# A change to a kernel

A Trainium2 kernel in Tile. Each change is traced through the code before it is run; then its result is given, and at the end why.

## The inputs

From the reference program:

~~~python
D_MODEL = 1024
BATCH = 1
SEQ = 512
DEPTH = 1
CTX_LEN = 256
GRID_W = 64
MIX_WIDTH = 2 * D_MODEL
SSD_DINNER = MIX_WIDTH // 2
SSD_HEADDIM = 64
SSD_HEADS = SSD_DINNER // SSD_HEADDIM
SSD_GROUPS = 2
SSD_STATE = 64
SSD_CHUNK = 128
SSD_CONV_CH = SSD_DINNER + 2 * SSD_GROUPS * SSD_STATE
GDN_WIDTH = MIX_WIDTH - SSD_DINNER
GDN_HEADDIM = 128
GDN_HEADS = GDN_WIDTH // GDN_HEADDIM
GDN_CHUNK = 64
GDN_CONV_CH = 3 * GDN_WIDTH
CONV_K = 5
N_DIR = 2
D_FF = 4 * D_MODEL
EPS = 1e-6
IN_SIZES = (SSD_DINNER, SSD_CONV_CH, N_DIR * SSD_HEADS, GDN_CONV_CH, GDN_WIDTH, N_DIR * GDN_HEADS, N_DIR * GDN_HEADS)
IN_DIM = sum(IN_SIZES)
kernel_name = 'hybrid_ssd_gdn_dit_block'
_first_inputs = setup_inputs
_narrow_inputs = setup_inputs
~~~

The reference program's inputs, by name, type and shape:

~~~text
x: float32 [1, 512, 1024]
c: float32 [1, 1024]
ctx: float32 [1, 256, 1024]
c_ctx: float32 [1024]
w_mod: float32 [1, 1024, 6144]
b_mod: float32 [1, 6144]
norm1_g: float32 [1, 1024]
w_in: float32 [1, 1024, 6464]
ssd_conv_w: float32 [1, 5, 1280]
ssd_conv_b: float32 [1, 1280]
ssd_dt_bias: float32 [1, 2, 16]
ssd_A_log: float32 [1, 2, 16]
ssd_D: float32 [1, 16]
ssd_norm_g: float32 [1, 1024]
gdn_conv_w: float32 [1, 5, 3072]
gdn_dt_bias: float32 [1, 2, 8]
gdn_A_log: float32 [1, 2, 8]
gdn_norm_g: float32 [1, 128]
w_out: float32 [1, 2048, 1024]
norm2_g: float32 [1, 1024]
w_mlp1: float32 [1, 1024, 4096]
w_mlp2: float32 [1, 4096, 1024]
final_g: float32 [1024]
~~~

## The kernel

This version passes the check below. Parts that the changes do not touch are left out, as marked.

~~~python
from contextlib import ExitStack
import concourse.bass as bass
import concourse.tile as tile
from concourse import mybir
from concourse.masks import make_identity
from concourse._compat import with_exitstack
F32 = mybir.dt.float32
F32R = mybir.dt.float32r
AF = mybir.ActivationFunctionType
ALU = mybir.AluOpType
PSUM = bass.MemoryType.PSUM
DRAM = bass.MemoryType.DRAM
P = 128
DM = 1024
KB = DM // P
LAT = 512
CTX = 256
TOK = LAT + CTX
NCH = TOK // P
NLC = LAT // P
ROW = 64
FF = 4096
EPS = 1e-6
NEG = -1.0e30
C_Z, C_X, C_B, C_C, C_DT, C_Q, C_K, C_V, C_G, C_A, C_BE = (
    0, 1024, 2048, 2176, 2304, 2336, 3360, 4384, 5408, 6432, 6448)
FWD = [4, 5, 0, 1, 2, 3]
BWD = [5, 4, 3, 2, 1, 0]
# ... lines 29 to 34 left out
):
    nc = tc.nc
    ACT, DVE, POOL, PE, SP = nc.scalar, nc.vector, nc.gpsimd, nc.tensor, nc.sync
    if dbg is None:
        dbg = lambda name, ap: None
    def pool(name, bufs=1, side=None, space=None, rw=None):
        kw = {}
        if side:
            kw["side"] = side
        if space:
            kw["space"] = space
        if rw:
            kw["reuse_waits"] = rw
        st = ctx.enter_context(ExitStack())
        return st.enter_context(tc.tile_pool(name=name, bufs=bufs, **kw)), st.close
    def mm(o, lhsT, rhs, start=True, stop=True):
        PE.matmul(o, lhsT=lhsT, rhs=rhs, start=start, stop=stop)
    def tr(o, i, n=P):
        PE.transpose(o, i, ident[:n, :n])
    def act(o, i, f, **kw):
        ACT.activation(out=o, in_=i, func=f, **kw)
    def cast(o, i):
        act(o, i, AF.Copy)
    def stt(o, a, s, b, op0, op1, eng=None):
        (eng or DVE).scalar_tensor_tensor(out=o, in0=a, scalar=s, in1=b, op0=op0, op1=op1)
    def tt(o, a, b, op, eng=None):
        (eng or DVE).tensor_tensor(out=o, in0=a, in1=b, op=op)
    def ts(o, a, s1, op0, s2=None, op1=None):
        kw = {} if op1 is None else {"op1": op1}
        DVE.tensor_scalar(out=o, in0=a, scalar1=s1, scalar2=s2, op0=op0, **kw)
    def vcopy(o, i):
        DVE.tensor_copy(out=o, in_=i)
    def recip(o, i):
        DVE.reciprocal(out=o, in_=i)
    def dma(o, i):
        SP.dma_start(out=o, in_=i)
    def bcast(ap, shape):
        return ap.to_broadcast(shape)
# ... lines 73 to 75 left out
    cp, _ = pool("const")
    wp, _ = pool("wpipe")
    dp, _ = pool("dram", space=DRAM)
# ... lines 79 to 82 left out
    def mxt(shape, name, pl=None, tag="mx"):
        return (pl or mx).tile(shape, F32, tag=tag, name=name)
    ident = cp.tile([P, P], F32, name="ident")
    make_identity(nc, ident)
    triU = cp.tile([P, P], F32, name="triU")
    triL = cp.tile([P, P], F32, name="triL")
    ones = cp.tile([P, P], F32, name="ones")
    onesg = cp.tile([P, P], F32, name="onesg")
    epst = cp.tile([P, 2], F32, name="epst")
# ... lines 92 to 95 left out
    for t_, pat, cm_ in ((triU, 1, -1), (triL, -1, 1)):
        POOL.memset(t_, 1.0)
        POOL.affine_select(out=t_, in_=t_, pattern=[[pat, P]], compare_op=ALU.is_ge, fill=0.0, base=0, channel_multiplier=cm_)
    POOL.memset(ones, 1.0)
    POOL.memset(onesg, 1.0 / 512)
    rowsD = dp.tile([64, TOK], F32, name="rowsD")
    yD = [dp.tile([2, P, LAT], F32, name=f"yD{kp}") for kp in range(8)]
    xcD = dp.tile([8, P, LAT], F32, name="xcD")
    rsD = dp.tile([2, LAT], F32, name="rsD")
    gD = dp.tile([4, DM], F32, name="gD")
    zD = dp.tile([8, P, LAT], F32, name="zD")
    kvD = dp.tile([8, 3, P, TOK], F32, name="kvD")
    qgD = dp.tile([8, 2, P, LAT], F32, name="qgD")
    mD = dp.tile([8, P, 2, LAT], F32, name="mD")
    invF = dp.tile([4, 2, P, 12 * P], F32, name="invF")
    blkD = dp.tile([4, 48, 1024], F32, name="blkD")
    invD = dp.tile([4, 2, 2, 48, 1024], F32, name="invD")
    sbD = dp.tile([4, P, TOK], F32, name="sbD")
    xkD = dp.tile([8, P, NCH, P], F32, name="xkD")
    vcol = cp.tile([P, 99], F32, name="vcol")
    scw = cp.tile([P, 50], F32, name="scw")
    gcw = cp.tile([P, 120], F32, name="gcw")
    hcb = cp.tile([P, 10], F32, name="hcb")
    sil = cp.tile([P, 2, KB], F32, name="sil")
    modc = cp.tile([P, 16, 2], F32, name="modc")
    Gc = cp.tile([P, KB, 2], F32, name="Gc")
    dcol = cp.tile([P, 8], F32, name="dcol")
    hggt = cp.tile([P, 1], F32, name="hggt")
    hgg = hggt[:, 0:1]
    hH = hp.tile([P, KB, TOK], F32R, name="hH")
    hL = hp.tile([P, KB, TOK], F32R, name="hL")
    V_B, V_N1, V_N2, V_SG, V_GG, V_CB = 0, 48, 56, 64, 72, 73
    class Weights:
        def __init__(self, order):
            self.order, self.st, self.hl = order, {}, {}
        def load(self, i):
            if i >= len(self.order) or i in self.st:
                return
            src, name = self.order[i]
            st = wp.tile([P, 1024], F32, tag="st", bufs=2, name=f"st_{name}")
            if callable(src):
                src(st)
            else:
                n = src.shape[1]
                dma(st.rearrange("p (k n) -> p k n", n=n), src.rearrange("(k p) n -> p k n", p=P))
            self.st[i] = st
        def split(self, i, half, leng=None):
            if i >= len(self.order):
                return
            self.load(i)
            name = self.order[i][1]
            if half == 0:
                self.hl[i] = (wp.tile([P, 1024], F32R, tag="wH", bufs=2, name=f"wH_{name}"),
                              wp.tile([P, 1024], F32R, tag="wL", bufs=2, name=f"wL_{name}"))
            H, L = self.hl[i]
            c_ = slice(512 * half, 512 * half + 512)
            cast(H[:, c_], self.st[i][:, c_])
            tt(L[:, c_], self.st[i][:, c_], H[:, c_].bitcast(F32), ALU.subtract, leng or POOL)
    def small_src(st):
        v = st.rearrange("p (k n) -> p k n", n=P)
        POOL.memset(st, 0.0)
        wv = w_in2.rearrange("(k p) n -> p k n", p=P)
        for d in range(2):
            dma(v[:, :, 32 * d:32 * d + 16], wv[:, :, C_DT + 16 * d:C_DT + 16 * d + 16])
            dma(v[:, :, 32 * d + 16:32 * d + 24], wv[:, :, C_A + 8 * d:C_A + 8 * d + 8])
        dma(v[:, :, 64:80], wv[:, :, C_BE:C_BE + 16])
    def wcols(c0):
        return w_in2[:, c0:c0 + P]
    s0, close_s0 = pool("stage0")
    wm = {i: s0.tile([P, KB, 512], F32, tag="wm", bufs=3, name=f"wm{i}") for i in (0, 2, 1, 3)}
    xs = s0.tile([P, 4, DM], F32, name="xs")
    cs = s0.tile([P, 2, DM], F32, name="cs")
    vrow = s0.tile([P, P], F32, name="vrow")
    crow = s0.tile([50, P], F32, name="crow")
    grow = s0.tile([120, P], F32, name="grow")
# ... lines 171 to 187 left out
    for hh in range(2):
# ... lines 189 to 198 left out
    chalf = s0.tile([P, 16], F32, name="chalf")
    cth0 = s0.tile([P, 16], F32, name="cth0")
# ... lines 201 to 203 left out
    ss0 = s0.tile([P, 6], F32, name="ss0")
    rs0 = s0.tile([P, 6], F32, name="rs0")
    junk = s0.tile([P, DM], F32, name="junk")
    xT = s0.tile([P, KB, TOK], F32, name="xT")
    src6 = [xs[:, i, :] for i in range(4)] + [cs[:, i, :] for i in range(2)]
    def xnorm():
        for i in range(6):
            act(junk, src6[i], AF.Square, accum_out=ss0[:, i:i + 1])
        act(rs0, ss0, AF.Sqrt, scale=1.0 / DM, bias=eps_c)
        recip(rs0, rs0)
        for i in range(6):
            ts(src6[i], src6[i], rs0[:, i:i + 1], ALU.mult)
    def xtrans(k):
        pa = mxt([P, LAT], f"xtp{k}", m0)
        pb = mxt([P, CTX], f"xtq{k}", m0)
        for i in range(4):
            tr(pa[:, i * P:(i + 1) * P], xs[:, i, k * P:(k + 1) * P])
        for i in range(2):
            tr(pb[:, i * P:(i + 1) * P], cs[:, i, k * P:(k + 1) * P])
        cast(xT[:, k, 0:LAT], pa)
        vcopy(xT[:, k, LAT:], pb)
    def hmod(k):
        for (a, b, s) in ((0, LAT, 0), (LAT, TOK, 1)):
            ts(xT[:, k, a:b], xT[:, k, a:b], Gc[:, k, s:s + 1], ALU.mult, modc[:, k, s:s + 1], ALU.add)
        cast(hH[:, k, :], xT[:, k, :])
        tt(hL[:, k, :], xT[:, k, :], hH[:, k, :].bitcast(F32), ALU.subtract)
    def modrow(j):
        mp = mxt([2, 512], f"mp{j}", m0)
        for k in range(KB):
            mm(mp, sil[:, :, k], wm[j][:, k, :], k == 0, k == KB - 1)
        mrow = s0.tile([2, 512], F32, tag="mrow", bufs=2, name=f"mrow{j}")
        cast(mrow, mp)
        return mrow
    def modcol(j, mrow):
        mt = mxt([P, 4, 2], f"mt{j}", m0)
        for q in range(4):
            tr(mt[:, q, :], mrow[:, q * P:(q + 1) * P], 2)
        tt(modc[:, 4 * j:4 * j + 4, :], mt, bcast(vcol[:, V_B + 4 * j:V_B + 4 * j + 4].unsqueeze(2), [P, 4, 2]), ALU.add)
        if j >= 2:
            q0 = 4 * (j - 2)
            stt(Gc[:, q0:q0 + 4, :], modc[:, 8 + q0:12 + q0, :], 1.0,
                bcast(vcol[:, V_N1 + q0:V_N1 + q0 + 4].unsqueeze(2), [P, 4, 2]), ALU.add, ALU.mult)
# ... lines 246 to 263 left out
    sm = cp.tile([P, 4], F32, name="sm")
# ... lines 265 to 274 left out
    gcol = cp.tile([P, NCH, 64], F32, name="gcol")
    bc = cp.tile([P, NCH, 64], F32, name="bc")
    wst = cp.tile([P, NCH, 64], F32, name="wst")
    dec = cp.tile([P, NCH, 64], F32, name="dec")
    eg = cp.tile([P, NCH, 64], F32, name="eg")
    dcat = cp.tile([P, 5, 16], F32, name="dcat")
    r2 = cp.tile([P, 8, NCH], F32, name="r2")
    nr2 = cp.tile([P, 8, NCH], F32, name="nr2")
    nrin = cp.tile([P, 8, NCH], F32, name="nrin")
    nber = cp.tile([P, 8, 2, NCH], F32, name="nber")
    rowsV = rowsD.rearrange("(d h) t -> h d t", d=2)
    cv, close_cv = pool("conv", side="right", rw="tile")
    items = [("sm", small_src, True)]
    def item(n_, i):
        c0 = {"k": C_K, "v": C_V, "q": C_Q, "g": C_G, "x": C_X, "z": C_Z}[n_]
        items.append((f"{n_}{i}", wcols(c0 + P * i), n_ in "kvx"))
# ... lines 291 to 301 left out
    W = Weights([(src, name) for name, src, _ in items])
    posts = {}
    pos = [0]
# ... lines 305 to 308 left out
    def proj():
        i = pos[0]
        pos[0] += 1
        name, _, cx = items[i]
        W.split(i + 1, 0)
        W.split(i + 1, 1)
        W.load(i + 2)
        H, L = W.hl.pop(i)
        Hv = H.rearrange("p (k n) -> p k n", n=P)
        Lv = L.rearrange("p (k n) -> p k n", n=P)
        pl = pj.tile([P, LAT], F32, tag="pl", bufs=2, name=f"pl_{name}")
        pc = pj.tile([P, CTX], F32, tag="pc", bufs=1, name=f"pc_{name}") if cx else None
        for ps, a, b in ((pl, 0, LAT), (pc, LAT, TOK)):
            if ps is not None:
                for k in range(KB):
                    for m, (w_, h_) in enumerate(((Hv, hH), (Hv, hL), (Lv, hH))):
                        mm(ps, w_[:, k, :], h_[:, k, a:b], k == 0 and m == 0, k == KB - 1 and m == 2)
        posts[name if name == "sm" else name[0]](name, pl, pc)
    def upto(name):
        while pos[0] < len(items):
            last = items[pos[0]][0] == name
            proj()
            if last:
                break
    def conv(pl, pc, wc, bcol, outl, outc, name):
        y = cv.tile([P, TOK], F32, tag="cy", bufs=2, name=f"cy_{name}")
        th = cv.tile([P, TOK], F32, tag="cth", bufs=1, name=f"cth_{name}")
        kw = dict(scale=wc(2))
        if bcol is not None:
            kw["bias"] = bcol
        parts = [(pl, 0, LAT, outl, ROW)]
        if pc is not None:
            parts.append((pc, LAT, TOK, outc, CTX))
        for (ps, a, b, oo, rw) in parts:
            act(y[:, a:b], ps, AF.Identity, **kw)
            xv = ps.rearrange("p (r w) -> p r w", w=rw)
            yv = y[:, a:b].rearrange("p (r w) -> p r w", w=rw)
            for t in (0, 1, 3, 4):
                d = t - 2
                lo, hi = max(0, -d), rw - max(0, d)
                stt(yv[:, :, lo:hi], xv[:, :, lo + d:hi + d], wc(t), yv[:, :, lo:hi], ALU.mult, ALU.add)
            act(th[:, a:b], y[:, a:b], AF.Tanh)
            stt(oo, th[:, a:b], 1.0, y[:, a:b], ALU.add, ALU.mult)
    swc = lambda t: (lambda i: scw[:, 10 * i + t:10 * i + t + 1])
    gwc = lambda t: (lambda i: gcw[:, 24 * i + t:24 * i + t + 1])
    def split6(t0, t1, n):
        return t0[:, n * P:(n + 1) * P] if n < NLC else t1[:, (n - NLC) * P:(n - NLC + 1) * P]
    def chunks(ap):
        return ap.rearrange("p (n j) -> p n j", j=P)
    def post_sm(name, pl, pc):
        R = 80
        T = {n_: cv.tile([R, TOK], F32, tag=tg, bufs=2, name=n_)
# ... lines 361 to 379 left out
        gT = cv.tile([P, NCH, 64], F32, tag="w2", bufs=2, name="gT")
        lT = cv.tile([P, NCH, R], F32, tag="w2", bufs=2, name="lT")
# ... lines 382 to 412 left out
        for s in range(1, 5):
            vcopy(dcat[0:64, s, :], dec[0:64, FWD[s], 0:16])
            vcopy(dcat[64:128, s, :], dec[64:128, BWD[s], 32:48])
    def tokmajor(src, name):
        t0 = mxt([P, LAT], f"{name}t0")
        t1 = mxt([P, CTX], f"{name}t1")
        for n in range(NCH):
            tr(split6(t0, t1, n), src[:, n * P:(n + 1) * P])
        return t0, t1
    box_bc = {}
    def post_B(name, pl, pc):
        BT = cv.tile([P, TOK], F32, tag="BT", bufs=1, name="BT")
        box_bc["B"] = BT
        conv(pl, pc, swc(8), hcb[:, 8:9], BT[:, 0:LAT], BT[:, LAT:], "B")
        Bt_ = cv.tile([P, NCH, P], F32, tag="tokm", bufs=2, name="Btok")
        t0, t1 = tokmajor(BT, "B")
        cast(Bt_[:, 0:NLC, :], chunks(t0))
        vcopy(Bt_[:, NLC:, :], chunks(t1))
        dma(sbD[0], Bt_.rearrange("p n j -> p (n j)"))
    def post_C(name, pl, pc):
        CT = cv.tile([P, LAT], F32, tag="w2", bufs=2, name="CT")
        conv(pl, None, swc(9), hcb[:, 9:10], CT, None, "C")
        for g in range(2):
            q = slice(64 * g, 64 * g + 64)
            sp_ = mxt([P, NLC, P], f"Sp{g}")
            for n in range(NLC):
                mm(sp_[:, n, :], box_bc["B"][q, n * P:(n + 1) * P], CT[q, n * P:(n + 1) * P])
            ss = cv.tile([P, LAT], F32, tag="w2", bufs=2, name=f"Ss{g}")
            cast(ss, sp_.rearrange("p n i -> p (n i)"))
            dma(sbD[1 + g, :, 0:LAT], ss)
        dma(sbD[3, :, 0:LAT], CT)
    def post_x(name, pl, pc):
        ct = int(name[1:])
        xT_ = cv.tile([P, TOK], F32, tag="vT", bufs=2, name=f"xT{ct}")
        conv(pl, pc, swc(ct), hcb[:, ct:ct + 1], xT_[:, 0:LAT], xT_[:, LAT:], name)
        xt = cv.tile([P, NCH, P], F32, tag="tokm", bufs=2, name=f"xt{ct}")
        dma(xcD[ct], xT_[:, 0:LAT])
        t0, t1 = tokmajor(xT_, name)
        cast(xt[:, 0:NLC, :], chunks(t0))
        cast(xt[:, NLC:, :], chunks(t1))
        dma(xkD[ct], xt)
    kTs = {}
    def post_k(name, pl, pc):
        h = int(name[1:])
        kT = kTs[h] = cv.tile([P, TOK], F32, tag="kT", bufs=4, name=f"kT{h}")
        conv(pl, pc, gwc(8 + h), None, kT[:, 0:LAT], kT[:, LAT:], name)
        dma(kvD[h, 2], kT)
        kt = cv.tile([P, NCH, P], F32, tag="tokm", bufs=2, name=f"kt{h}")
        jk = cv.tile([P, P], F32, tag="jk", bufs=1, name=f"jk{h}")
        t0, t1 = tokmajor(kT, name)
        for n in range(NCH):
            act(jk, split6(t0, t1, n), AF.Square, accum_out=r2[:, h, n:n + 1])
        cast(kt[:, 0:NLC, :], chunks(t0))
        cast(kt[:, NLC:, :], chunks(t1))
        dma(kvD[h, 0], kt.rearrange("p n j -> p (n j)"))
        if h % 2 == 0:
            return
        hs = slice(h - 1, h + 1)
        ts(r2[:, hs, :], r2[:, hs, :], EPS, ALU.add)
        act(nrin[:, hs, :], r2[:, hs, :], AF.Sqrt)
        ts(nrin[:, hs, :], nrin[:, hs, :], -1.0, ALU.mult)
        recip(nr2[:, hs, :], r2[:, hs, :])
        ts(nr2[:, hs, :], nr2[:, hs, :], -1.0, ALU.mult)
        for h_ in (h - 1, h):
            for d in range(2):
                tt(nber[:, h_, d, :], wst[:, :, 32 * d + 16 + h_], nr2[:, h_, :], ALU.mult)
    def post_v(name, pl, pc):
        h = int(name[1:])
        vT = cv.tile([P, TOK], F32, tag="vT", bufs=2, name=f"vT{h}")
        conv(pl, pc, gwc(16 + h), None, vT[:, 0:LAT], vT[:, LAT:], name)
        vt = cv.tile([P, NCH, P], F32, tag="tokm", bufs=2, name=f"vt{h}")
        t0, t1 = tokmajor(vT, name)
        for n in range(NCH):
            act(vt[:, n, :], split6(t0, t1, n), AF.Copy, scale=nrin[:, h, n:n + 1])
        dma(kvD[h, 1], vt.rearrange("p n j -> p (n j)"))
    def post_q(name, pl, pc):
        h = int(name[1:])
        qT = cv.tile([P, LAT], F32, tag="w2", bufs=2, name=f"qT{h}")
        conv(pl, None, gwc(h), None, qT, None, name)
        dma(qgD[h, 0], qT)
    def gate(name, pl, dst):
        th = (zc if name[0] == "z" else cv).tile([P, LAT], F32, tag="w2", bufs=2, name=f"th_{name}")
        act(th, pl, AF.Tanh, scale=0.5)
        stt(th, th, 1.0, pl, ALU.add, ALU.mult)
        dma(dst, th)
    posts.update(sm=post_sm, B=post_B, C=post_C, x=post_x, k=post_k, v=post_v, q=post_q,
                 g=lambda name, pl, pc: gate(name, pl, qgD[int(name[1:]), 1]),
                 z=lambda name, pl, pc: gate(name, pl, zD[int(name[1:])]))
    def evac(o, i, eng):
        (cast if eng is ACT else vcopy)(o, i)
    def masked(rw, n):
        for d_, pat, cm_ in ((0, 1, -1), (1, -1, 1)):
            POOL.affine_select(out=rw[:, d_], in_=rw[:, d_], pattern=[[0, n], [pat, P]], compare_op=ALU.is_ge, fill=NEG,
                               base=0, channel_multiplier=cm_)
    iv, close_iv = pool("inv", rw="tile")
    ip, close_ip = pool("invp", space=PSUM, rw="tile")
    kqt = lambda shape, name: ip.tile(shape, F32, tag="kq", bufs=1, name=name)
    zzt = lambda shape, name: ip.tile(shape, F32, tag="zz", bufs=2, name=name)
    ND = iv.tile([112, 32, 32], F32, name="ND")
    YD = iv.tile([112, 32, 32], F32, name="YD")
    TD = iv.tile([112, 256], F32, name="TD")
    Yf = iv.tile([P, 12, P], F32, name="Yf")
    Yb = iv.tile([P, 12, P], F32, name="Yb")
    X = iv.tile([P, 12, 96], F32, name="X")
    POOL.memset(ND, 0.0)
    POOL.memset(YD, 0.0)
    POOL.memset(X, 0.0)
    POOL.memset(Yf, 0.0)
    POOL.memset(Yb, 0.0)
    NDf = ND.rearrange("p j i -> p (j i)")
    YDf = YD.rearrange("p j i -> p (j i)")
    def inverse(b):
        hs = [2 * b, 2 * b + 1]
        At = iv.tile([P, 2, NCH, P], F32, tag="At", bufs=2, name=f"At{b}")
        for hh, h in enumerate(hs):
            rwL = iv.tile([P, 2, NLC, P], F32, tag="rwL", bufs=2, name=f"rwL{h}")
            rwC = iv.tile([P, 2, 2, P], F32, tag="rwC", bufs=2, name=f"rwC{h}")
            dma(rwL.rearrange("p d n i -> p d (n i)"), rowsV[16 + h, :, 0:LAT].partition_broadcast(P))
            dma(rwC.rearrange("p d n i -> p d (n i)"), rowsV[16 + h, :, LAT:TOK].partition_broadcast(P))
            qT = iv.tile([P, LAT], F32, tag="qT", bufs=2, name=f"qTr{h}")
            dma(qT, qgD[h, 0])
            masked(rwL, NLC)
            masked(rwC, 2)
            for d in range(2):
# ... lines 537 to 541 left out
            for n0, n1 in ((0, NLC), (NLC, NCH)):
# ... lines 543 to 553 left out
            dma(mD[h], rwL.rearrange("p d n i -> p d (n i)"))
# ... lines 555 to 560 left out
        vcopy(ND[64:112], YD[64:112].rearrange("p j i -> p i j"))
        POOL.affine_select(out=YD, in_=ND, pattern=[[-1, 32], [1, 32]], compare_op=ALU.is_ge, fill=0.0, base=-1, channel_multiplier=0)
# ... lines 563 to 568 left out
        vcopy(ND, YD.rearrange("p j i -> p i j"))
# ... lines 570 to 572 left out
        def blk(v, d):
            return invD[b, v, d].rearrange("(c b) (j i) -> b j c i", b=4, i=32)
# ... lines 575 to 584 left out
        z1 = zzt([P, 12, 32], f"z1_{b}")
# ... lines 586 to 592 left out
        Z1 = iv.tile([P, 12, 32], F32, tag="Z", bufs=1, name=f"Z1_{b}")
# ... lines 594 to 610 left out
        Z2 = iv.tile([P, 12, 64], F32, tag="Z", bufs=1, name=f"Z2_{b}")
# ... lines 612 to 626 left out
        for d, y in ((0, Yf), (1, Yb)):
            dma(invF[b, d], y.rearrange("p c i -> p (c i)"))
    proj()
    for b in range(4):
        upto(f"q{2 * b + 1}")
        inverse(b)
    upto("g7")
# ... lines 634 to 637 left out
    sxt = lambda shape, name: sx.tile(shape, F32, tag="sx", name=name)
    def scan_load(b):
        hs = [2 * b, 2 * b + 1]
        Y = [gd.tile([P, 12, P], F32, tag=f"Y{d}", bufs=1, name=f"Ys{b}_{d}") for d in range(2)]
        for d in range(2):
            dma(Y[d].rearrange("p c i -> p (c i)"), invF[b, d])
        kT = gd.tile([P, 2, TOK], F32, tag="kT", bufs=1, name=f"kTs{b}")
        kt = gd.tile([P, 2, NCH, P], F32, tag="kt", bufs=1, name=f"ktr{b}")
        vt = gd.tile([P, 2, NCH, P], F32, tag="vt", bufs=1, name=f"vtr{b}")
        M = gd.tile([P, 2, 2, NLC, P], F32, tag="M", bufs=1, name=f"M{b}")
        qT = gd.tile([P, 2, LAT], F32, tag="qT", bufs=1, name=f"qTs{b}")
        for hh, h in enumerate(hs):
            dma(vt[:, hh].rearrange("p n j -> p (n j)"), kvD[h, 1])
            dma(kT[:, hh], kvD[h, 2])
            dma(kt[:, hh].rearrange("p n j -> p (n j)"), kvD[h, 0])
        for hh, h in enumerate(hs):
            dma(M[:, hh].rearrange("p d n i -> p d (n i)"), mD[h])
            dma(qT[:, hh], qgD[h, 0])
        return Y, kT, kt, vt, M, qT
    def scan(b):
        hs = [2 * b, 2 * b + 1]
        Y, kT, kt, vt, M, qT = scan_load(b)
        oT = gd.tile([P, 2, NLC, P], F32, tag="oT", bufs=1, name=f"oT{b}")
        S = {}
        seen = set()
        chains = [(hh, h, d, (FWD, BWD)[d]) for hh, h in enumerate(hs) for d in range(2)]
        for s in range(6):
            rr, pps, vns, pvs = {}, {}, {}, {}
            for i, (hh, h, d, seq) in enumerate(chains):
# ... lines 667 to 672 left out
                rr[i] = gd.tile([P, P], F32, tag="r", bufs=4, name=f"r{h}_{d}_{s}")
                stt(rr[i], ks, eg[:, n, 32 * d + 16 + h:32 * d + 17 + h], vt[:, hh, n, :], ALU.mult, ALU.add)
            for i, (hh, h, d, seq) in enumerate(chains):
# ... lines 676 to 678 left out
                if s < 5:
                    vns[i] = gd.tile([P, P], F32, tag="vn", bufs=4, name=f"vn{h}_{d}_{s}")
                    act(vns[i], pp, AF.Copy, scale=nber[:, h, d, n:n + 1])
                if n < NLC:
                    pvs[i] = gd.tile([P, P], F32, tag="pv", bufs=4, name=f"pv{h}_{d}_{s}")
                    act(pvs[i], pp, AF.Copy, scale=nr2[:, h, n:n + 1])
            old = dict(S)
            if s < 5:
                for i, (hh, h, d, seq) in enumerate(chains):
# ... lines 688 to 690 left out
                    S[i] = gd.tile([P, P], F32, tag=f"S{i}", bufs=2, name=f"S{h}_{d}_{s}")
# ... lines 692 to 709 left out
            yield
        ss = gd.tile([P, 2, NLC], F32, tag="ss", bufs=2, name=f"ss{b}")
        qq = sxt([P, 2, NLC], f"qq{b}")
        for hh, h in enumerate(hs):
            q2 = qT[:, hh]
            tt(q2, q2, q2, ALU.mult, POOL)
            for n in range(NLC):
                jo = gd.tile([P, P], F32, tag="jo", bufs=1, name=f"jo{h}")
# ... lines 718 to 720 left out
        act(ss, ss, AF.Sqrt, bias=epq_c)
        recip(ss, ss)
        for hh, h in enumerate(hs):
            for n in range(NLC):
                act(oT[:, hh, n, :], oT[:, hh, n, :], AF.Copy, scale=ss[:, hh, n:n + 1])
            sg = gd.tile([P, LAT], F32, tag="sg", bufs=2, name=f"sgr{h}")
# ... lines 727 to 731 left out
            dma(yD[4 + b][hh], sg)
        yield
    md, close_md = pool("mods", side="right", rw="tile")
    def mods():
        for idx in range(2, 6):
            for hf in range(2):
                c0 = idx * DM + 512 * hf
                a = md.tile([P, 512], F32, tag="macc", bufs=1, name=f"macc{idx}_{hf}")
                br = md.tile([1, 512], F32, tag="br", bufs=1, name=f"br{idx}_{hf}")
                dma(br, b_mod[:, c0:c0 + 512])
                for k in range(KB):
                    w = md.tile([P, 512], F32, tag="mw", bufs=2, name=f"mw{idx}_{hf}_{k}")
                    dma(w, w_md[P * k:P * k + P, c0:c0 + 512])
                    if k == 0:
                        ts(a, w, sil[:, 0, 0:1], ALU.mult)
                    else:
                        stt(a, w, sil[:, 0, k:k + 1], a, ALU.mult, ALU.add)
                ps = mxt([1, 512], f"mrp{idx}_{hf}")
                mm(ps, ones[:, 0:1], a)
                tt(br, ps, br, ALU.add)
                dma(gD[idx - 2:idx - 1, 512 * hf:512 * hf + 512], br)
                yield
    MG = mods()
    for b in range(2):
        for _ in scan(b):
            next(MG, None)
        upto("x3" if b == 0 else "x7")
    for _ in MG:
        pass
# ... lines 761 to 763 left out
    sd, close_sd = pool("ssd", side="right", rw="tile")
    syt = lambda shape, name: mxt(shape, name)
    def ssd_consts():
        Bt = sd.tile([P, NCH, P], F32, name="Bt")
        Sg = sd.tile([P, 2, NLC, P], F32, name="Sg")
        CC = sd.tile([P, 2, LAT], F32, name="CC")
        dma(Bt.rearrange("p n j -> p (n j)"), sbD[0])
        for g in range(2):
            dma(Sg[:, g].rearrange("p n i -> p (n i)"), sbD[1 + g, :, 0:LAT])
            for dd in range(2):
                dma(CC[64 * dd:64 * dd + 64, g, :], sbD[3, 64 * g:64 * g + 64, 0:LAT])
        return Bt, Sg, CC
    def ssd():
        Bt, Sg, CC = ssd_consts()
        for ct in range(8):
            g, t = divmod(ct, 4)
            xt = sd.tile([P, NCH, P], F32, tag="xt", bufs=2, name=f"xtr{ct}")
            dma(xt, xkD[ct])
            sz = sd.tile([P, LAT], F32, tag="sz", bufs=2, name=f"szr{ct}")
            dma(sz, zD[ct])
            xr = sd.tile([P, LAT], F32, tag="xr", bufs=2, name=f"xr{ct}")
            dma(xr, xcD[ct])
            heads = []
            for hh in range(2):
                h = 2 * ct + hh
                rw = sd.tile([P, 2, NLC, P], F32, tag="rw", bufs=2, name=f"rw{h}")
                dma(rw.rearrange("p d n i -> p d (n i)"), rowsV[h, :, 0:LAT].partition_broadcast(P))
                er = sd.tile([P, LAT], F32, tag="er", bufs=2, name=f"er{h}")
                for dd in range(2):
                    dma(er[64 * dd:64 * dd + 64, :], rowsV[h, dd, 0:LAT].partition_broadcast(64))
                masked(rw, NLC)
# ... lines 795 to 799 left out
                Mt = sd.tile([P, NLC, P], F32, tag="Mt", bufs=2, name=f"Mt{h}")
# ... lines 801 to 804 left out
            for dd in range(2):
                x_ = sd.tile([P, NCH, 2, 64], F32, tag="xw", bufs=2, name=f"xw{ct}_{dd}")
# ... lines 807 to 816 left out
            hs_ = sd.tile([P, 5, P], F32, tag="hs", bufs=1, name=f"hs{ct}")
            HG = sd.tile([P, NLC, P], F32, tag="HG", bufs=2, name=f"HG{ct}")
# ... lines 819 to 835 left out
            dma(yD[ct // 2][ct % 2], sz)
            if t == 0:
                sqa = sd.tile([P, LAT], F32, tag="sqa", bufs=1, name=f"sqa{g}")
# ... lines 839 to 842 left out
            if t == 3:
# ... lines 844 to 847 left out
                dma(rsD[g:g + 1], sqa[0:1])
            yield
    SS = ssd()
    for b in (2, 3):
        for i, _ in enumerate(scan(b)):
            if i % 2:
                next(SS, None)
            if i % 2 == 0:
                proj()
    for _ in SS:
        pass
# ... lines 859 to 865 left out
    mx, _ = pool("mx2", bufs=4, space=PSUM, rw="tile")
    yg, close_yg = pool("yG", side="right", rw="tile")
    ys, close_ys = pool("yS", side="right", rw="tile")
    accp, _ = pool("acc", bufs=1, side="right", space=PSUM, rw="tile")
    tl, _ = pool("tail", rw="tile")
    tw, close_tw = pool("tail2", rw="tile")
    KO = [4, 5, 6, 7, 0, 1, 2, 3]
# ... lines 873 to 886 left out
    W = Weights(order)
# ... lines 888 to 891 left out
    x2 = tl.tile([P, 4, DM], F32, name="x2")
    g1r = tw.tile([P, DM], F32, name="g1r")
    g2r = tl.tile([P, DM], F32, name="g2r")
    fgr = tl.tile([P, DM], F32, name="fgr")
    rsz = ys.tile([P, 2, LAT], F32, name="rsz")
    yHLs = {kp: [(ys if kp < 4 else yg).tile([P, 2, LAT], F32R, name=f"y{hl}{kp}") for hl in "HL"] for kp in range(8)}
    yHL = []
    for kp in KO:
        st = yg.tile([P, 2, LAT], F32, tag="yst", bufs=3, name=f"yst{kp}")
# ... lines 901 to 914 left out
    mod2 = cp.tile([P, 16], F32, name="mod2")
    G2 = cp.tile([P, KB], F32, name="G2")
# ... lines 917 to 921 left out
    def use(key, parts):
        i = place[key]
        HL = W.hl.pop(i)
        for j, p in enumerate(parts(*HL)):
            p()
            if j == 0:
                W.split(i + 1, 0)
            if j == 1:
                W.split(i + 1, 1)
                W.load(i + 2)
    def sweep(key, hf, lhs, acc, post):
        for kp in range(8):
            def parts(H, L, kp=kp):
                def one(t):
                    ts_ = slice(t * P, t * P + P)
                    for e in range(2):
                        k = 2 * kp + e
                        aH, aL = lhs(k)
                        c_ = slice(512 * e, 512 * e + 512)
                        mm(acc[t], aH[:, ts_], H[:, c_], k == 0, False)
                        mm(acc[t], aH[:, ts_], L[:, c_], False, False)
                        mm(acc[t], aL[:, ts_], H[:, c_], False, k == 15)
                    if kp == 7:
                        post(t)
                return [lambda t=t: one(t) for t in range(4)]
            use(key + (kp,), parts)
    def resid(acc, hf, grow):
        def f(t):
            tmp = tl.tile([P, 512], F32, tag="rtmp", bufs=2, name="rtmp")
            c_ = slice(512 * hf, 512 * hf + 512)
            tt(tmp, acc[t], grow[:, c_], ALU.mult)
            tt(x2[:, t, c_], x2[:, t, c_], tmp, ALU.add)
        return f
    def accs(kind, name):
        if kind:
            return [mx.tile([P, 512], F32, tag="mx", name=f"{name}{t}") for t in range(4)]
        return [accp.tile([P, 512], F32, tag=f"acc{t}", name=f"{name}{t}") for t in range(4)]
    st2 = tl.tile([P, 8], F32, name="st2")
    xns = {}
    def rms_cols(t, o):
        jk = tl.tile([P, DM], F32, tag="xn", bufs=1, name="jk2")
        act(jk, x2[:, t, :], AF.Square, accum_out=st2[:, o + t:o + t + 1])
        act(st2[:, o + t:o + t + 1], st2[:, o + t:o + t + 1], AF.Sqrt, scale=1.0 / DM, bias=eps_c)
        recip(st2[:, o + t:o + t + 1], st2[:, o + t:o + t + 1])
# ... lines 966 to 972 left out
    def post_wo(t):
        r1(t)
        rms_cols(t, 0)
        xns[t] = tl.tile([P, DM], F32, tag="xn2", bufs=4, name=f"xn{t}")
        ts(xns[t], x2[:, t, :], st2[:, t:t + 1], ALU.mult)
# ... lines 978 to 982 left out
    h2, _ = pool("h2", side="right", rw="tile")
    h2H = h2.tile([P, KB, LAT], F32R, name="h2H")
    h2L = h2.tile([P, KB, LAT], F32R, name="h2L")
    def h2T(tp):
        for k in range(KB):
            ps = mxt([P, 256], f"h2p{tp}_{k}")
            for e in range(2):
                tr(ps[:, e * P:(e + 1) * P], xns[2 * tp + e][:, k * P:(k + 1) * P])
            hf_ = tl.tile([P, 256], F32, tag="h2f", bufs=3, name="h2f")
            act(hf_, ps, AF.Identity, scale=G2[:, k:k + 1], bias=mod2[:, k:k + 1])
            t_ = slice(256 * tp, 256 * tp + 256)
            vcopy(h2H[:, k, t_], hf_)
            tt(h2L[:, k, t_], hf_, h2H[:, k, t_].bitcast(F32), ALU.subtract)
    aHL = {}
    def mlp1(f, cols=((0, LAT),), between=None):
        def parts(H, L):
            ps = mxt([P, LAT], f"m1p{f}")
            def ks(k0, k1, a, b):
                for k in range(k0, k1):
                    wH_, wL_ = H[:, P * k:P * k + P], L[:, P * k:P * k + P]
                    mm(ps[:, a:b], wH_, h2H[:, k, a:b], k == 0, False)
                    mm(ps[:, a:b], wH_, h2L[:, k, a:b], False, False)
                    mm(ps[:, a:b], wL_, h2H[:, k, a:b], False, k == KB - 1)
            def fin():
                rl = tl.tile([P, LAT], F32, tag="rl", bufs=2, name=f"rl{f}")
                act(rl, ps, AF.Relu)
                tt(rl, rl, rl, ALU.mult)
                aH = h2.tile([P, LAT], F32R, tag="aH", bufs=16, name=f"aH{f}")
                aL = h2.tile([P, LAT], F32R, tag="aL", bufs=16, name=f"aL{f}")
                cast(aH, rl)
                tt(aL, rl, aH.bitcast(F32), ALU.subtract)
                aHL[f] = (aH, aL)
# ... lines 1015 to 1021 left out
    for fh in range(2):
        for f in range(16 * fh, 16 * fh + 16):
            mlp1(f, ((0, 256), (256, 512)) if f == 0 else ((0, LAT),))
        for hf in range(2):
# ... lines 1026 to 1028 left out
            def post(t, rs_=rs_, last=last):
                rs_(t)
                if last:
                    rms_cols(t, 4)
                    ot = tl.tile([P, DM], F32, tag="xn2", bufs=4, name=f"ot{t}")
                    stt(ot, x2[:, t, :], st2[:, 4 + t:5 + t], fgr, ALU.mult, ALU.mult)
                    dma(out[0, t * P:(t + 1) * P, :], ot)
            sweep(("m2", fh, hf), hf, lambda k: aHL[16 * fh + k], am, post)
_INS = ['x', 'c', 'ctx', 'c_ctx', 'w_mod', 'b_mod', 'norm1_g', 'w_in', 'ssd_conv_w', 'ssd_conv_b',
        'ssd_dt_bias', 'ssd_A_log', 'ssd_D', 'ssd_norm_g', 'gdn_conv_w', 'gdn_dt_bias', 'gdn_A_log',
        'gdn_norm_g', 'w_out', 'norm2_g', 'w_mlp1', 'w_mlp2', 'final_g']
_OUTS = [((1, 512, 1024), 'float32')]
def kernel(**inputs):
# ... lines 1042 to 1048 left out
    for name in _INS:
        a = _np.ascontiguousarray(inputs[name])
        arrays[f"in_{name}_dram"] = a
        args.append(nc.dram_tensor(f"in_{name}_dram", a.shape, _mybir.dt.from_np(a.dtype), kind="ExternalInput").ap())
    for i, (shape, dtype) in enumerate(_OUTS):
        dt = _mybir.dt.from_np(_np.dtype(dtype))
        args.append(nc.dram_tensor(f"out_{i}_dram", shape, dt, kind="ExternalOutput").ap())
# ... lines 1056 to 1061 left out
~~~

## The check

Each version is built for the chip and then run in the instruction-level simulator with its race detector on. The run must end, and the outputs must be finite and agree with the reference within bounds. A version can fail by a data race, a semaphore race, a deadlock, NaN or inf, wrong values, a read of memory that it has not written, or a refusal by the build. The simulator fills memory that was never written with NaN and refuses most reads of bytes that still belong to an earlier tile. Tile gives a tile its slot at its first write; tiles of one tag take their slots in the order in which the code first writes them, while other ready work may be reordered; a deadlock over slots is found when the kernel is built. The race detector takes semaphore waits and drains, with what follows from them, as order. Queue order serves between TensorE's matmuls and transposes, except in the row-tile case below; on another engine it does not order a compute instruction's write after an earlier compute instruction's read, whatever the distance. It also counts as data races, when nothing orders them, two engines on one PSUM bank and 32-partition quadrant, reads included; two matmuls from different row tiles of one tiling mode into one bank and quadrant; and two Pool instructions in which different Q7 cores both read or both write the same 16 partitions, the cores being counted from each operand's start partition. A wait on an engine's compute instruction covers its earlier compute instructions. Most reads of SBUF or PSUM bytes last written under another tensor's name are refused, padding included.

## Change 1, to the kernel above

~~~diff
--- before.py
+++ after.py
@@ -1,3 +1,4 @@
+import heapq
 from contextlib import ExitStack
 import concourse.bass as bass
 import concourse.tile as tile
@@ -66,8 +67,8 @@
         DVE.tensor_copy(out=o, in_=i)
     def recip(o, i):
         DVE.reciprocal(out=o, in_=i)
-    def dma(o, i):
-        SP.dma_start(out=o, in_=i)
+    def dma(o, i, q=None):
+        (q or SP).dma_start(out=o, in_=i)
     def bcast(ap, shape):
         return ap.to_broadcast(shape)
     x2d = x[0]
@@ -137,7 +138,7 @@
                 src(st)
             else:
                 n = src.shape[1]
-                dma(st.rearrange("p (k n) -> p k n", n=n), src.rearrange("(k p) n -> p k n", p=P))
+                dma(st.rearrange("p (k n) -> p k n", n=n), src.rearrange("(k p) n -> p k n", p=P), ACT)
             self.st[i] = st
         def split(self, i, half, leng=None):
             if i >= len(self.order):
@@ -282,6 +283,7 @@
     nr2 = cp.tile([P, 8, NCH], F32, name="nr2")
     nrin = cp.tile([P, 8, NCH], F32, name="nrin")
     nber = cp.tile([P, 8, 2, NCH], F32, name="nber")
+    RATE, ZRATE, SUB = 1.3, 2.6, 30.0
     rowsV = rowsD.rearrange("(d h) t -> h d t", d=2)
     cv, close_cv = pool("conv", side="right", rw="tile")
     items = [("sm", small_src, True)]
@@ -324,12 +326,48 @@
                     for m, (w_, h_) in enumerate(((Hv, hH), (Hv, hL), (Lv, hH))):
                         mm(ps, w_[:, k, :], h_[:, k, a:b], k == 0 and m == 0, k == KB - 1 and m == 2)
         posts[name if name == "sm" else name[0]](name, pl, pc)
-    def upto(name):
-        while pos[0] < len(items):
-            last = items[pos[0]][0] == name
+    plan, now, done = [], [0.0, 0], set()
+    def at(t, fn):
+        heapq.heappush(plan, (t, now[1], fn))
+        now[1] += 1
+    def go(gen, t=None):
+        def one():
+            d = next(gen, None)
+            if d is not None:
+                at(now[0] + d, one)
+        at(now[0] if t is None else t, one)
+    def play(*until):
+        while not all(u in done for u in until):
+            t, _, fn = heapq.heappop(plan)
+            now[0] = max(now[0], t)
+            fn()
+    pend = {}
+    def store(tag, fn, d, key=None):
+        def put():
+            fn()
+            done.add(key)
+        box = [put]
+        pend.setdefault(tag, []).append(box)
+        def run():
+            if box:
+                box.pop()()
+        at(now[0] + d, run)
+    def settle(tag, bufs):
+        q = pend.setdefault(tag, [])
+        while len(q) >= bufs:
+            box = q.pop(0)
+            if box:
+                box.pop()()
+    def stream(names, rate):
+        for i in range(names):
+            name, _, cx = items[pos[0]]
+            while closed(name):
+                yield 1.0
             proj()
-            if last:
-                break
+            done.add(name)
+            yield rate * (7.7 if cx else 5.2)
+    def closed(name):
+        return name in ("k4", "k5", "k6", "k7") and f"kk{int(name[1]) // 2 - 2}" not in done
     def conv(pl, pc, wc, bcol, outl, outc, name):
         y = cv.tile([P, TOK], F32, tag="cy", bufs=2, name=f"cy_{name}")
         th = cv.tile([P, TOK], F32, tag="cth", bufs=1, name=f"cth_{name}")
@@ -424,12 +462,14 @@
         BT = cv.tile([P, TOK], F32, tag="BT", bufs=1, name="BT")
         box_bc["B"] = BT
         conv(pl, pc, swc(8), hcb[:, 8:9], BT[:, 0:LAT], BT[:, LAT:], "B")
+        settle("tokm", 2)
         Bt_ = cv.tile([P, NCH, P], F32, tag="tokm", bufs=2, name="Btok")
         t0, t1 = tokmajor(BT, "B")
         cast(Bt_[:, 0:NLC, :], chunks(t0))
         vcopy(Bt_[:, NLC:, :], chunks(t1))
-        dma(sbD[0], Bt_.rearrange("p n j -> p (n j)"))
+        store("tokm", lambda: dma(sbD[0], Bt_.rearrange("p n j -> p (n j)")), 9)
     def post_C(name, pl, pc):
+        settle("w2", 2)
         CT = cv.tile([P, LAT], F32, tag="w2", bufs=2, name="CT")
         conv(pl, None, swc(9), hcb[:, 9:10], CT, None, "C")
         for g in range(2):
@@ -437,26 +477,29 @@
             sp_ = mxt([P, NLC, P], f"Sp{g}")
             for n in range(NLC):
                 mm(sp_[:, n, :], box_bc["B"][q, n * P:(n + 1) * P], CT[q, n * P:(n + 1) * P])
-            ss = cv.tile([P, LAT], F32, tag="w2", bufs=2, name=f"Ss{g}")
+            ss = cv.tile([P, LAT], F32, tag="Ss", bufs=1, name=f"Ss{g}")
             cast(ss, sp_.rearrange("p n i -> p (n i)"))
             dma(sbD[1 + g, :, 0:LAT], ss)
-        dma(sbD[3, :, 0:LAT], CT)
+        store("w2", lambda: dma(sbD[3, :, 0:LAT], CT), 1)
     def post_x(name, pl, pc):
         ct = int(name[1:])
+        settle("vT", 2)
+        settle("tokm", 2)
         xT_ = cv.tile([P, TOK], F32, tag="vT", bufs=2, name=f"xT{ct}")
         conv(pl, pc, swc(ct), hcb[:, ct:ct + 1], xT_[:, 0:LAT], xT_[:, LAT:], name)
         xt = cv.tile([P, NCH, P], F32, tag="tokm", bufs=2, name=f"xt{ct}")
-        dma(xcD[ct], xT_[:, 0:LAT])
+        store("vT", lambda: dma(xcD[ct], xT_[:, 0:LAT]), 7)
         t0, t1 = tokmajor(xT_, name)
         cast(xt[:, 0:NLC, :], chunks(t0))
         cast(xt[:, NLC:, :], chunks(t1))
-        dma(xkD[ct], xt)
+        store("tokm", lambda: dma(xkD[ct], xt), 9)
     kTs = {}
     def post_k(name, pl, pc):
         h = int(name[1:])
         kT = kTs[h] = cv.tile([P, TOK], F32, tag="kT", bufs=4, name=f"kT{h}")
         conv(pl, pc, gwc(8 + h), None, kT[:, 0:LAT], kT[:, LAT:], name)
-        dma(kvD[h, 2], kT)
+        at(now[0] + 7, lambda: dma(kvD[h, 2], kT))
+        settle("tokm", 2)
         kt = cv.tile([P, NCH, P], F32, tag="tokm", bufs=2, name=f"kt{h}")
         jk = cv.tile([P, P], F32, tag="jk", bufs=1, name=f"jk{h}")
         t0, t1 = tokmajor(kT, name)
@@ -464,7 +507,7 @@
             act(jk, split6(t0, t1, n), AF.Square, accum_out=r2[:, h, n:n + 1])
         cast(kt[:, 0:NLC, :], chunks(t0))
         cast(kt[:, NLC:, :], chunks(t1))
-        dma(kvD[h, 0], kt.rearrange("p n j -> p (n j)"))
+        store("tokm", lambda: dma(kvD[h, 0], kt.rearrange("p n j -> p (n j)")), 9, f"k{h}s")
         if h % 2 == 0:
             return
         hs = slice(h - 1, h + 1)
@@ -478,23 +521,28 @@
                 tt(nber[:, h_, d, :], wst[:, :, 32 * d + 16 + h_], nr2[:, h_, :], ALU.mult)
     def post_v(name, pl, pc):
         h = int(name[1:])
+        settle("vT", 2)
+        settle("tokm", 2)
+        store("vT", lambda: None, 0)
         vT = cv.tile([P, TOK], F32, tag="vT", bufs=2, name=f"vT{h}")
         conv(pl, pc, gwc(16 + h), None, vT[:, 0:LAT], vT[:, LAT:], name)
         vt = cv.tile([P, NCH, P], F32, tag="tokm", bufs=2, name=f"vt{h}")
         t0, t1 = tokmajor(vT, name)
         for n in range(NCH):
             act(vt[:, n, :], split6(t0, t1, n), AF.Copy, scale=nrin[:, h, n:n + 1])
-        dma(kvD[h, 1], vt.rearrange("p n j -> p (n j)"))
+        store("tokm", lambda: dma(kvD[h, 1], vt.rearrange("p n j -> p (n j)")), 9, f"v{h}s")
     def post_q(name, pl, pc):
         h = int(name[1:])
+        settle("w2", 2)
         qT = cv.tile([P, LAT], F32, tag="w2", bufs=2, name=f"qT{h}")
         conv(pl, None, gwc(h), None, qT, None, name)
-        dma(qgD[h, 0], qT)
+        store("w2", lambda: dma(qgD[h, 0], qT), 6, f"q{h}s")
     def gate(name, pl, dst):
+        settle("w2", 2)
         th = (zc if name[0] == "z" else cv).tile([P, LAT], F32, tag="w2", bufs=2, name=f"th_{name}")
         act(th, pl, AF.Tanh, scale=0.5)
         stt(th, th, 1.0, pl, ALU.add, ALU.mult)
-        dma(dst, th)
+        store("w2", lambda: dma(dst, th), 4, name + "s")
     posts.update(sm=post_sm, B=post_B, C=post_C, x=post_x, k=post_k, v=post_v, q=post_q,
                  g=lambda name, pl, pc: gate(name, pl, qgD[int(name[1:]), 1]),
                  z=lambda name, pl, pc: gate(name, pl, zD[int(name[1:])]))
@@ -508,29 +556,36 @@
     ip, close_ip = pool("invp", space=PSUM, rw="tile")
     kqt = lambda shape, name: ip.tile(shape, F32, tag="kq", bufs=1, name=name)
     zzt = lambda shape, name: ip.tile(shape, F32, tag="zz", bufs=2, name=name)
-    ND = iv.tile([112, 32, 32], F32, name="ND")
-    YD = iv.tile([112, 32, 32], F32, name="YD")
+    NDs = [iv.tile([112, 32, 32], F32, name=f"ND{i}") for i in range(2)]
+    YDs = [iv.tile([112, 32, 32], F32, name=f"YD{i}") for i in range(2)]
     TD = iv.tile([112, 256], F32, name="TD")
     Yf = iv.tile([P, 12, P], F32, name="Yf")
     Yb = iv.tile([P, 12, P], F32, name="Yb")
     X = iv.tile([P, 12, 96], F32, name="X")
-    POOL.memset(ND, 0.0)
-    POOL.memset(YD, 0.0)
+    for t_ in NDs + YDs:
+        POOL.memset(t_, 0.0)
     POOL.memset(X, 0.0)
     POOL.memset(Yf, 0.0)
     POOL.memset(Yb, 0.0)
-    NDf = ND.rearrange("p j i -> p (j i)")
-    YDf = YD.rearrange("p j i -> p (j i)")
+    free = {"sub": 0.0}
     def inverse(b):
         hs = [2 * b, 2 * b + 1]
+        while f"k{2 * b}" not in done or (b > 0 and f"kk{b - 1}" not in done) or (b > 1 and f"inv{b - 2}" not in done):
+            yield 1.0
         At = iv.tile([P, 2, NCH, P], F32, tag="At", bufs=2, name=f"At{b}")
+        ND, YD = NDs[b % 2], YDs[b % 2]
+        NDf = ND.rearrange("p j i -> p (j i)")
+        YDf = YD.rearrange("p j i -> p (j i)")
+        rws, qTs = [], []
         for hh, h in enumerate(hs):
             rwL = iv.tile([P, 2, NLC, P], F32, tag="rwL", bufs=2, name=f"rwL{h}")
             rwC = iv.tile([P, 2, 2, P], F32, tag="rwC", bufs=2, name=f"rwC{h}")
             dma(rwL.rearrange("p d n i -> p d (n i)"), rowsV[16 + h, :, 0:LAT].partition_broadcast(P))
             dma(rwC.rearrange("p d n i -> p d (n i)"), rowsV[16 + h, :, LAT:TOK].partition_broadcast(P))
-            qT = iv.tile([P, LAT], F32, tag="qT", bufs=2, name=f"qTr{h}")
-            dma(qT, qgD[h, 0])
+            rws.append((rwL, rwC))
+        yield 3.0
+        for hh, h in enumerate(hs):
+            rwL, rwC = rws[hh]
             masked(rwL, NLC)
             masked(rwC, 2)
             for d in range(2):
@@ -539,6 +594,16 @@
                     act(w, w, AF.Exp, bias=bc[:, n, 32 * d + 16 + h:32 * d + 16 + h + 1])
             tt(At[:, hh, 0:NLC], rwL[:, 0], rwL[:, 1], ALU.add, POOL)
             tt(At[:, hh, NLC:], rwC[:, 0], rwC[:, 1], ALU.add, POOL)
+            yield 3.0
+        while not {f"q{2 * b}s", f"q{2 * b + 1}s"} <= done:
+            yield 1.0
+        for hh, h in enumerate(hs):
+            qT = iv.tile([P, LAT], F32, tag="qT", bufs=2, name=f"qTr{h}")
+            dma(qT, qgD[h, 0])
+            qTs.append(qT)
+        for hh, h in enumerate(hs):
+            rwL, rwC = rws[hh]
+            qT = qTs[hh]
             for n0, n1 in ((0, NLC), (NLC, NCH)):
                 kk = kqt([P, n1 - n0, P], f"kk{n0}_{h}")
                 for n in range(n0, n1):
@@ -551,13 +616,20 @@
                 mm(q0[:, n, :], kTs[h][:, n * P:(n + 1) * P], qT[:, n * P:(n + 1) * P])
             for d in range(2):
                 tt(rwL[:, d], q0, rwL[:, d], ALU.mult)
-            dma(mD[h], rwL.rearrange("p d n i -> p d (n i)"))
+        done.add(f"kk{b}")
+        yield 7.0
+        for hh, h in enumerate(hs):
+            dma(mD[h], rws[hh][0].rearrange("p d n i -> p d (n i)"))
         Av = At.rearrange("p h n i -> p (h n) i")
         bv = blkD[b].rearrange("(c b) (j i) -> b j c i", b=4, i=32)
         for q in range(4):
             dma(bv[q], Av[32 * q:32 * q + 32, :, 32 * q:32 * q + 32])
         dma(NDf[0:48], blkD[b])
         dma(YDf[64:112], blkD[b])
+        yield 4.0
+        while now[0] < free["sub"]:
+            yield 1.0
+        free["sub"] = now[0] + SUB
         vcopy(ND[64:112], YD[64:112].rearrange("p j i -> p i j"))
         POOL.affine_select(out=YD, in_=ND, pattern=[[-1, 32], [1, 32]], compare_op=ALU.is_ge, fill=0.0, base=-1, channel_multiplier=0)
         DVE.memset(YDf[:, 0:1024:33], 1.0)
@@ -566,10 +638,14 @@
             tv = TD[:, 0:j * w].rearrange("p (a c) -> p a c", c=w)
             tt(tv, bcast(YD[:, 0:j, j:j + 1], [112, j, w]), bcast(ND[:, j:j + 1, j + 1:32], [112, j, w]), ALU.mult)
             tt(YD[:, 0:j, j + 1:32], YD[:, 0:j, j + 1:32], tv, ALU.add)
+            yield SUB / 30
         vcopy(ND, YD.rearrange("p j i -> p i j"))
         for v, srcf in ((0, YDf), (1, NDf)):
             for d in range(2):
                 dma(invD[b, v, d], srcf[64 * d:64 * d + 48])
+        if b:
+            while f"inv{b - 1}" not in done:
+                yield 1.0
         def blk(v, d):
             return invD[b, v, d].rearrange("(c b) (j i) -> b j c i", b=4, i=32)
         for q in range(4):
@@ -582,6 +658,7 @@
             s = slice(32 * q, 32 * q + 32)
             dma(Yf[s, :, s], blk(0, 0)[q])
             dma(Yb[s, :, s], blk(1, 1)[q])
+        yield 5.0
         z1 = zzt([P, 12, 32], f"z1_{b}")
         sl = lambda q: slice(32 * q, 32 * q + 32)
         xf = {0: slice(0, 32), 2: slice(64, 96)}
@@ -624,13 +701,14 @@
                 mm(y2[hi, c6, :], Z2[lo, cc, :], Yb[lo, cc, lo])
             evac(Yf[lo, 6 * e:6 * e + 6, hi], y2[lo], ACT)
             evac(Yb[hi, 6 * e:6 * e + 6, lo], y2[hi], DVE)
+        yield 20.0
         for d, y in ((0, Yf), (1, Yb)):
             dma(invF[b, d], y.rearrange("p c i -> p (c i)"))
-    proj()
+        done.add(f"inv{b}")
+    go(stream(len(items) - 8, RATE))
     for b in range(4):
-        upto(f"q{2 * b + 1}")
-        inverse(b)
-    upto("g7")
+        go(inverse(b))
+    play("inv3")
     close_ip()
     close_iv()
     gd, close_gd = pool("gdn", rw="tile")
@@ -656,7 +734,10 @@
         return Y, kT, kt, vt, M, qT
     def scan(b):
         hs = [2 * b, 2 * b + 1]
+        while not {f"{c}{h}s" for c in "kvqg" for h in hs} | {f"inv{b}"} <= done:
+            yield 1.0
         Y, kT, kt, vt, M, qT = scan_load(b)
+        yield 8.0
         oT = gd.tile([P, 2, NLC, P], F32, tag="oT", bufs=1, name=f"oT{b}")
         S = {}
         seen = set()
@@ -707,7 +788,7 @@
                     seen.add((hh, n))
                     cast(od, op[:, 0])
                 stt(od, op[:, 1], eg[:, n, 32 * d + 16 + h:32 * d + 17 + h], od, ALU.mult, ALU.add)
-            yield
+            yield 5.5
         ss = gd.tile([P, 2, NLC], F32, tag="ss", bufs=2, name=f"ss{b}")
         qq = sxt([P, 2, NLC], f"qq{b}")
         for hh, h in enumerate(hs):
@@ -729,8 +810,9 @@
             for n in range(NLC):
                 tr(yt[:, n * P:(n + 1) * P], oT[:, hh, n, :])
             stt(sg, yt, hgg, sg, ALU.mult, ALU.mult)
-            dma(yD[4 + b][hh], sg)
-        yield
+            at(now[0] + 6, lambda hh=hh, sg=sg: dma(yD[4 + b][hh], sg))
+        yield 6.5
+        done.add(f"scan{b}")
     md, close_md = pool("mods", side="right", rw="tile")
     def mods():
         for idx in range(2, 6):
@@ -742,6 +824,7 @@
                 for k in range(KB):
                     w = md.tile([P, 512], F32, tag="mw", bufs=2, name=f"mw{idx}_{hf}_{k}")
                     dma(w, w_md[P * k:P * k + P, c0:c0 + 512])
+                    yield 1.2
                     if k == 0:
                         ts(a, w, sil[:, 0, 0:1], ALU.mult)
                     else:
@@ -749,15 +832,19 @@
                 ps = mxt([1, 512], f"mrp{idx}_{hf}")
                 mm(ps, ones[:, 0:1], a)
                 tt(br, ps, br, ALU.add)
+                yield 3.0
                 dma(gD[idx - 2:idx - 1, 512 * hf:512 * hf + 512], br)
-                yield
-    MG = mods()
-    for b in range(2):
-        for _ in scan(b):
-            next(MG, None)
-        upto("x3" if b == 0 else "x7")
-    for _ in MG:
-        pass
+        done.add("mods")
+    def scans(bs):
+        for b in bs:
+            yield from scan(b)
+    go(mods())
+    go(scans((0, 1)))
+    play("scan1", "x7", "mods")
+    while plan and any(box for q in pend.values() for box in q):
+        t, _, fn = heapq.heappop(plan)
+        now[0] = max(now[0], t)
+        fn()
     close_md()
     close_cv()
     zc, close_zc = pool("zc", side="right", rw="tile")
@@ -780,9 +867,11 @@
             xt = sd.tile([P, NCH, P], F32, tag="xt", bufs=2, name=f"xtr{ct}")
             dma(xt, xkD[ct])
             sz = sd.tile([P, LAT], F32, tag="sz", bufs=2, name=f"szr{ct}")
-            dma(sz, zD[ct])
             xr = sd.tile([P, LAT], F32, tag="xr", bufs=2, name=f"xr{ct}")
             dma(xr, xcD[ct])
+            while f"z{ct}s" not in done:
+                yield 1.0
+            dma(sz, zD[ct])
             heads = []
             for hh in range(2):
                 h = 2 * ct + hh
@@ -791,6 +880,7 @@
                 er = sd.tile([P, LAT], F32, tag="er", bufs=2, name=f"er{h}")
                 for dd in range(2):
                     dma(er[64 * dd:64 * dd + 64, :], rowsV[h, dd, 0:LAT].partition_broadcast(64))
+                yield 2.0
                 masked(rw, NLC)
                 act(er, er, AF.Exp)
                 for dd in range(2):
@@ -833,7 +923,7 @@
                     mm(o, HG[:, n, c_], er[:, n * P:(n + 1) * P], False, True)
             stt(xr, xr, dcol[:, ct:ct + 1], yp, ALU.mult, ALU.add)
             stt(sz, xr, 0.5, sz, ALU.mult, ALU.mult)
-            dma(yD[ct // 2][ct % 2], sz)
+            at(now[0] + 5, lambda ct=ct, sz=sz: dma(yD[ct // 2][ct % 2], sz))
             if t == 0:
                 sqa = sd.tile([P, LAT], F32, tag="sqa", bufs=1, name=f"sqa{g}")
                 act(sqa, sz, AF.Square)
@@ -845,17 +935,17 @@
                 mm(stp, onesg[:, 0:1], sqa)
                 act(sqa[0:1], stp, AF.Sqrt, bias=eps_c[0:1])
                 recip(sqa[0:1], sqa[0:1])
-                dma(rsD[g:g + 1], sqa[0:1])
-            yield
-    SS = ssd()
-    for b in (2, 3):
-        for i, _ in enumerate(scan(b)):
-            if i % 2:
-                next(SS, None)
-            if i % 2 == 0:
-                proj()
-    for _ in SS:
-        pass
+                at(now[0] + 6, lambda g=g, sqa=sqa: dma(rsD[g:g + 1], sqa[0:1]))
+            yield 6.5
+        done.add("ssd")
+    go(scans((2, 3)))
+    go(stream(8, ZRATE))
+    go(ssd(), now[0] + 4)
+    play("scan3", "ssd", "z7")
+    while plan:
+        t, _, fn = heapq.heappop(plan)
+        now[0] = max(now[0], t)
+        fn()
     close_sd()
     close_zc()
     close_h()
~~~

### Trace

1. Hunks in order.
- `heapq` import. `dma` gains a queue argument, and weight loads into tag `st` now issue from ACT.
- New scheduling constants, and host-side `plan`, `now`, `done`, `at`, `go`, `play`, `store`, `settle`, `stream`, `closed`.
- B, C, x, k, v, q and gate stores are emitted later. `Ss` moves from tag `w2` to its own tag, bufs=1.
- ND and YD become pairs. `inverse` becomes a generator with waits, its qT load is later, and the mD store comes after `yield 7.0`.
- `scan`, `mods` and `ssd` yield delays. The yD and rsD stores are delayed. The driver loops become `play` calls plus two drains.

2. The ACT queue. `(q or SP).dma_start` with ACT is a plain float32 copy from DRAM to SBUF. The Trainium skill's DMA page allows plain copies from SP and ACT. The `st` tile's readers are `cast` on ACT and a subtract on POOL. A third `st` load waits for both readers of the first, and neither depends on that load. Only inputs are read through it, so no DRAM write needs ordering against it. `small_src` keeps its own SP copies.

3. Host heap. Entries are `(t, counter, fn)` and the counter is unique, so functions are never compared. `go` stops a generator when `next` gives None, and every printed yield gives a number. `not {..} | {..} <= done` groups as not ((A | B) <= done), which is the intended test. The drain loops assign `t`, `_` and `fn` in the outer function, while the printed lambdas and helpers that use `t` bind their own.

4. `settle` on tag `w2`, bufs=2. By hand: q0 finds q empty, leaving q=[q0]. The next w2 tile finds length 1, leaving [q0, a]. The third finds length 2, pops q0 and runs its store if the box still holds it, leaving [a, b]. So the store of a tile always precedes the first write of the tile two later. If the timed `run` comes afterwards, `if box` is false and no second store is emitted. gT and lT of post_sm have no delayed store. With zc, z0 finds one stale box and z1 two; the stale one is popped. z2 pops z0. This works across the pool change.

5. `tokm` and `vT`. post_v puts a None store into `vT`, which keeps the count equal to the tiles; x0 after v7 therefore counts correctly. post_k settles `tokm` only, and its kT store is a plain `at(now+7)`. Could `k{h}s` become true through an early settle before kvD[h, 2] is written? It could, but scan(b) also wants `inv{b}`, which lies at least 3+3+3+7+4+31+5+20 units after k{2b}. The kT store is in program order long before scan_load.

6. kT slots, bufs=4. k0 to k3 fill them. k4 and k5 wait for `kk0`, k6 and k7 for `kk1`. `kk{b}` is added after the kk and q0 matmuls of both heads, so the last engine read of kTs[2b] is already emitted. Can the stream block for ever? kk0 wants q0s and q1s. The item list is left out, but the old driver ran `upto(q1)` before `inverse(0)` with the same four slots, which had to hold k0 through that point. kk1 wants q3s, kk0 and k2; the old driver likewise reached q3 before `inverse(1)`. The exact position of k4 relative to q1 is not printed.

7. rwL, bufs=2, is the most suspicious place. `done.add(f"kk{b}")` precedes `yield 7.0` and then `dma(mD[h], rws[hh][0]...)`. inverse(1) may wake within those 7 units and emit the rowsV load into rwL2 before rwL0's mD store. Is that a slot deadlock? rwL2 takes its slot at its first write and must wait for rwL0's accessors, including the mD store. That store needs only the finished `tt(rwL[:, d], q0, ...)`, which needs kT0, qT0 and rwL0. None depends on rwL2 or rwC2, and the store is ready work that may go ahead. rwC has no late reader at all. No cycle forms.

8. ND and YD. b=0 and b=2 use pair 0, b=1 and b=3 use pair 1. All four are memset, so rows 48 to 63 of each new tile hold zeros before `affine_select` reads all 112 partitions. inverse(2) waits for inv0 and inverse(3) for inv1. TD is shared. The substitution has 31 trips of SUB/30=1.0, one or so more than SUB, so two blocks may touch TD in neighbouring slots. Each trip writes and reads TD with no yield between, and the tile's dependencies order the rest. X, Yf and Yb are touched only after `inv{b-1}`, which follows the invF stores. At has two slots and the same wait.

9. DRAM order. qgD[h, 0] is read in inverse after `q..s`. blkD and invD are written and read in one flow. mD precedes `inv{b}`. qgD[h, 1] is covered by `name + "s"`, giving "g0s". xcD, xkD and sbD are emitted before ssd by the drain over `pend`. zD[ct] waits for `z{ct}s`. gD is complete at "mods". yD[4+b] is emitted at +6, before `scan{b}` at +6.5. The ssd yD (+5) and rsD (+6) stores precede the following 6.5 yield, and the final drain empties `plan`.

10. Closing pools. `close_iv` follows inv3, which follows every other inverse by the inv chain. `close_md` and `close_cv` follow scan1, x7, mods and the empty boxes; the last kT stores are much earlier, since scans need inv3-era time. Does any delayed lambda see altered data? kT, qT, th, xT_, rwL and sg are not rewritten after their store is queued; sz is only read by the printed Square line, lines 839-842 being left out. The yD and rsD lambdas bind `hh, sg`, `ct, sz` and `g, sqa` by default arguments.

11. PSUM. No printed yield falls between allocation and last use of a PSUM tile: in mods, `ps` is consumed before `yield 3.0`; in inverse, kk and q0 finish before `yield 7.0`, and z1 begins after `yield 5.0`. The ssd `yield 2.0` precedes the head's matmuls. Bank order between engines stays with Tile.

12. Space. ND and YD add 8192 bytes, Ss 2048. The printed inv pool comes to about 66 KB (decimal), conv 43.5, hH/hL 49.2, weights 24.6 and constants about 13. That is near 196 KB against about 212,800 bytes, though hidden tags prevent an exact sum. The gdn period adds only Ss.

13. Weighing. No certain fault appears. The riskiest new access is the late mD read of rwL beside the next block's rwL load, closed by that store being independent of the waiting tile. Left are the unseen item order and the hidden parts of inverse, scan and ssd. The forecast is a pass.

Verdict before the run: it passes the check (chance of passing: 82 in 100).

### Result

The version passed the check.

## Why change 1 passed

A near version produced NaN or inf:

~~~text
NonfiniteError: zD_105 has 65536 nan elements, 100%
~~~

From that version to this one (the hunks that bear on the fault; 7 others are left out):

~~~diff
--- before.py
+++ after.py
@@ -343,6 +343,9 @@
             fn()
     pend = {}
-    def store(tag, fn, d):
-        box = [fn]
+    def store(tag, fn, d, key=None):
+        def put():
+            fn()
+            done.add(key)
+        box = [put]
         pend.setdefault(tag, []).append(box)
         def run():
@@ -540,5 +543,5 @@
         act(th, pl, AF.Tanh, scale=0.5)
         stt(th, th, 1.0, pl, ALU.add, ALU.mult)
-        store("w2", lambda: dma(dst, th), 4)
+        store("w2", lambda: dma(dst, th), 4, name + "s")
     posts.update(sm=post_sm, B=post_B, C=post_C, x=post_x, k=post_k, v=post_v, q=post_q,
                  g=lambda name, pl, pc: gate(name, pl, qgD[int(name[1:]), 1]),
@@ -703,9 +705,9 @@
         for d, y in ((0, Yf), (1, Yb)):
             dma(invF[b, d], y.rearrange("p c i -> p (c i)"))
-        done.add(f"z{b}")
+        done.add(f"inv{b}")
     go(stream(len(items) - 8, RATE))
     for b in range(4):
         go(inverse(b))
-    play("z3")
+    play("inv3")
     close_ip()
     close_iv()
@@ -866,5 +870,5 @@
             xr = sd.tile([P, LAT], F32, tag="xr", bufs=2, name=f"xr{ct}")
             dma(xr, xcD[ct])
-            while f"z{ct}" not in done:
+            while f"z{ct}s" not in done:
                 yield 1.0
             dma(sz, zD[ct])
~~~

The emission order now hangs on strings in `done`. The weakest place is the read `dma(sz, zD[ct])` in `ssd`, because `stream` also does `done.add(name)` for z0 to z7 right after `proj()`, while the store into zD is queued 4 units later.

The line that keeps it right is `while f"z{ct}s" not in done`. Its key is added only in `put()`, after `fn()` has emitted the store.

The near version waited for `f"z{ct}"`. Its `inverse` added the same strings, `done.add(f"z{b}")` for b = 0 to 3, before `ssd` started. For ct 0 to 3 the wait was therefore already met, and the load was emitted with no earlier write of zD for Tile to depend on. The message names zD with 65536 NaN elements, which is 128 × 512, one slab `zD[ct]`. The slab is likely zD[0]; the message gives no index.

Here `inverse` adds `inv{b}` and the stores add their own keys. Two rules decide it. The near version shows Tile a read before any write, and the check fills unwritten memory with NaN.

On a chip. No chip run of this version is shown, and a pass in the simulator leaves that open.

The trace in hindsight. The forecast was right. Step 9 decided it with "zD[ct] waits for `z{ct}s`", though no step compared the keys that different generators add.

Step 4, "z0 finds one stale box": each settle and append leaves two boxes, so z0 finds two.

Step 5, "It could": the box of k{h} is popped by the second later `tokm` tile, at least 2 × 10.01 units on, while its store runs at +9, after the kT store at +7.

Step 8, "31 trips": only j = 1 to 30 give non-empty operands, so 30, which equals SUB and not one more; the 31 in the sum of step 5 should also be 30. The loop header is left out.

Steps 6, 10, 11 and 12 leaned partly on left-out lines. The pass settles the rwL slot doubt, the item order and the space.

To carry over. When host-side flags decide the order in which a DRAM store and its reload are emitted, list every place that adds each key and check that it is added only after the store itself is emitted. Check too that no other generator adds the same string.
